# A change to a kernel

A Trainium2 kernel in raw Bass for eight cores. Each change is traced through the code before it is run; then its result is given, and at the end why.

## The inputs

From the reference program:

~~~python
D_MODEL = 1024
BATCH = 16
SEQ = 2048
DEPTH = 2
N_META = 16
HEAD_DIM = 64
N_Q_HEADS = D_MODEL // HEAD_DIM
N_KV_HEADS = N_Q_HEADS // 4
GQA_GROUP = N_Q_HEADS // N_KV_HEADS
WINDOW = 128
BLOCK = 128
POOL_WINDOWS = (2, 4, 8, 16)
N_POOL_GROUPS = len(POOL_WINDOWS)
POOL_GROUP_DIM = D_MODEL // N_POOL_GROUPS
D_FF = ((8 * D_MODEL // 3 + 255) // 256) * 256
N_MIXERS = 2
N_ATTN_LAYERS = (DEPTH + 1) // N_MIXERS
N_POOL_LAYERS = DEPTH // N_MIXERS
QKV_DIM = (N_Q_HEADS + 2 * N_KV_HEADS) * HEAD_DIM
RMS_EPS = 1e-6
NEG_INF = -1e30
kernel_name = 'hybrid_window_gqa_multiscale_pool_macaron'
def setup_inputs(seed: int = 0) -> dict:
    key = jax.random.key(seed)
    ks = jax.random.split(key, 16)
    nrm = jax.random.normal
    f32 = jnp.float32
    return {
        'x': nrm(ks[0], (BATCH, SEQ, D_MODEL), f32),
        'meta_tokens': nrm(ks[1], (N_META, D_MODEL), f32),
        'ffn_norm': 1.0 + 0.02 * nrm(ks[2], (DEPTH, 2, D_MODEL), f32),
        'w_gate_up': nrm(ks[3], (DEPTH, 2, D_MODEL, 2 * D_FF), f32) * D_MODEL ** -0.5,
        'w_down': nrm(ks[4], (DEPTH, 2, D_FF, D_MODEL), f32) * D_FF ** -0.5,
        'mixer_norm': 1.0 + 0.02 * nrm(ks[5], (DEPTH, D_MODEL), f32),
        'w_qkv': nrm(ks[6], (N_ATTN_LAYERS, D_MODEL, QKV_DIM), f32) * D_MODEL ** -0.5,
        'q_norm': 1.0 + 0.02 * nrm(ks[7], (N_ATTN_LAYERS, HEAD_DIM), f32),
        'k_norm': 1.0 + 0.02 * nrm(ks[8], (N_ATTN_LAYERS, HEAD_DIM), f32),
        'sink_logit': nrm(ks[9], (N_ATTN_LAYERS, N_Q_HEADS), f32),
        'w_o': nrm(ks[10], (N_ATTN_LAYERS, N_Q_HEADS * HEAD_DIM, D_MODEL), f32) * (N_Q_HEADS * HEAD_DIM) ** -0.5,
        'w_pool_in': nrm(ks[11], (N_POOL_LAYERS, D_MODEL, D_MODEL), f32) * D_MODEL ** -0.5,
        'w_pool_group': nrm(ks[12], (N_POOL_LAYERS, N_POOL_GROUPS, POOL_GROUP_DIM, POOL_GROUP_DIM), f32) * POOL_GROUP_DIM ** -0.5,
        'pool_scale': 1.0 + 0.02 * nrm(ks[13], (N_POOL_LAYERS, D_MODEL), f32),
        'w_pool_out': nrm(ks[14], (N_POOL_LAYERS, D_MODEL, D_MODEL), f32) * D_MODEL ** -0.5,
    }
~~~

## The kernel

This version passes the check below. Parts that the changes do not touch are left out, as marked.

~~~python
import numpy as np
from contextlib import ExitStack
import concourse.bass as bass
import concourse.mybir as mybir
from concourse.bass_utils import run_bass_kernel_spmd
F32 = mybir.dt.float32
BF16 = mybir.dt.bfloat16
AF = mybir.ActivationFunctionType
ALU = mybir.AluOpType
AX = mybir.AxisListType
D = 1024
SEQ = 2048
NM = 16
L = SEQ + NM
KC = 8
NJ = 22
EPS = 1e-6
# ... lines 18 to 21 left out
    def __init__(self, name, lo=None, hi=None, grp=None, excl=False):
# ... lines 23 to 28 left out
        self.lo = lo
        self.hi = hi
        self.ov = []
class Op:
    __slots__ = ("idx", "eng", "thr", "fn", "dur", "deps", "sem", "inc", "nbytes", "val", "end", "done", "tag")
    def __init__(self, idx, eng, thr, fn, dur, deps, sem, inc, nbytes):
        self.idx = idx
        self.eng = eng
        self.thr = thr
        self.fn = fn
        self.dur = dur
        self.deps = deps
        self.sem = sem
        self.inc = inc
        self.nbytes = nbytes
# ... lines 44 to 50 stand in the diff
    def __init__(self):
        self.ops = []
        self.tag = ""
        self.bufs = []
        self.semkeys = []
    def buf(self, name, lo=None, size=None, grp=None, excl=False):
        b = Buf(name, lo, None if lo is None else lo + size, grp, excl)
        if lo is not None:
            for o in self.bufs:
                if o.lo < b.hi and b.lo < o.hi and (grp is None or o.grp != grp):
                    o.ov.append(b)
                    b.ov.append(o)
            self.bufs.append(b)
        return b
    def _add(self, eng, thr, fn, dur, reads, writes, sem, inc, nbytes, also):
# ... lines 66 to 83 left out
        op = Op(idx, eng, thr, fn, dur, deps, sem, inc, nbytes)
# ... lines 85 to 95 left out
    def op(self, eng, thr, fn, dur, reads=(), writes=(), also=False):
        return self._add(eng, thr, fn, dur, reads, writes, eng, 1, 0, also)
    def dma(self, eng, thr, semkey, items, nbytes, reads=(), writes=()):
        if semkey not in self.semkeys:
            self.semkeys.append(semkey)
        dur = (0.6 if eng == "pool" else 0.06) * len(items)
        return self._add(eng, thr, items, dur, reads, writes, semkey, 16 * len(items), nbytes, False)
# ... lines 103 to 167 left out
    def emit(self, order, block, semobj, last):
        ops = self.ops
        def run(e, h):
            known = {}
            for o in order[e]:
# ... lines 173 to 183 left out
                if o.nbytes:
                    for dst, src in o.fn:
                        h.dma_start(out=dst, in_=src).then_inc(semobj[o.sem], 16)
# ... lines 187 to 194 left out
        def _(h):
            run("pe", h)
        @block.scalar
        def _(h):
            run("act", h)
        @block.vector
        def _(h):
            run("dve", h)
        @block.gpsimd
        def _(h):
# ... lines 205 to 207 left out
def t_dve(n):
    return 0.16 + n / 960.0
def t_act(n):
    return 0.2 + n / 1200.0
KS = 4
JS = [(0, 4), (4, 8), (8, 12), (12, 17), (17, 22)]
U0 = [(0, 400), (400, 384), (784, 256)]
U1 = [(1040, 512), (1552, 512)]
# ... lines 216 to 224 stand in the diff
        return nc.dram_tensor(name, list(shape), F32, kind="ExternalInput").ap()
    xT = din("xT", [2, 128, KC, L])
    wgu = din("wgu", [4, 128, NJ, 2048])
    wd = din("wd", [4, 128, KC, NJ * 128])
    cst_d = din("cst", [128, 208])
# ... lines 230 to 234 left out
    wq_d = din("wq", [128, KC, D])
# ... lines 236 to 244 left out
    R = Rec()
    with ExitStack() as st:
        ent = st.enter_context
        TOT = 220928
        sb = ent(nc.sbuf_tensor("sb", [128, TOT // 4], F32))
        ps = ent(nc.psum_tensor("ps", [128, 8, 512], F32))
        def carve(off, nbytes, dt=F32):
            a = sb[:, off // 4:(off + nbytes) // 4]
            return a.bitcast(BF16) if dt == BF16 else a
        class Area:
            def __init__(self, base):
                self.at = base
            def take(self, nbytes, dt=F32):
                off = self.at
                self.at += (nbytes + 31) // 32 * 32
                assert self.at <= TOT, (self.at, TOT)
                return off, carve(off, nbytes, dt)
        ar = Area(0)
        _, CST = ar.take(832)
        _, IDF = ar.take(512)
        _, IDB = ar.take(256, BF16)
        _, ONE = ar.take(256, BF16)
        gains = CST[:, 0:48].rearrange("p (g k) -> p g k", k=KC)
# ... lines 268 to 273 left out
        nhalf = CST[:, 139:140]
        invc = CST[:, 140:204].rearrange("p (g e) -> p g e", e=16)
        Bc = R.buf("cst")
        BPS = [R.buf("ps%d" % i, excl=True) for i in range(8)]
        XNo, XN = ar.take(KC * 1040 * 2, BF16)
        ACo, AC = ar.take(NJ * 1040 * 2, BF16)
        NW = 5
# ... lines 281 to 297 stand in the diff
        rot = {}
        def nxt(key, n):
            v = rot.get(key, 0)
            rot[key] = (v + 1) % n
            return v
        HB = {}
        def h_new(stage, s, t0, t1):
            e = (t0, t1, [R.buf("h") for _ in range(KC)])
            HB.setdefault((stage, s), []).append(e)
            return e[2]
        def h_bufs(stage, s, t0, t1, m=None):
            if stage < 0:
                return []
            out = []
            got = 0
            for a, b, bufs in HB[(stage, s)]:
                if a < t1 and t0 < b:
                    got += min(b, t1) - max(a, t0)
                    out += bufs if m is None else [bufs[m]]
            assert got == t1 - t0, (stage, s, t0, t1, got)
            return out
        def h_ap(stage, s, t0, t1):
# ... lines 320 to 339 stand in the diff
            blk = [(min(i * m, n - m), m) for i in range(nb)]
            i = nxt("rr", 2)
            ra, bra = RA[i]
            rb, brb = RB[i]
            def mm(h):
                for j, (a, w) in enumerate(blk):
                    for k in range(kc):
                        ins = h.matmul(ps[:w, bk, 508 + j:509 + j], lhsT=Sv[:, k, a:a + w], rhs=ONE[:, 0:1], start=(k == 0), stop=(k == kc - 1))
                return ins
            R.op("pe", thr, mm, 0.09 * nb * kc, reads=[bsq, Bc], writes=[BPS[bk]])
            R.op("dve", thr, lambda h: h.tensor_scalar(out=ra[:m, 0:nb], in0=ps[:m, bk, 508:508 + nb], scalar1=1.0 / D, scalar2=EPS, op0=ALU.mult, op1=ALU.add),
                 0.2, reads=[BPS[bk]], writes=[bra])
            R.op("pool", thr, lambda h: h.tensor_tensor(out=rb[:m, 0:nb], in0=ra[:m, 0:nb], in1=nhalf[:m, :].to_broadcast([m, nb]), op=ALU.pow),
                 0.6 + 0.15 * nb, reads=[bra, Bc], writes=[brb])
            def mt(h):
                for j, (a, w) in enumerate(blk):
# ... lines 356 to 361 stand in the diff
            nt = sum(n for _, n in tiles)
            subs = subtiles(tiles)
            XV = XN[:, 0:KC * nt].rearrange("p (k t) -> p k t", k=KC)
            AV = AC[:, 0:NJ * nt].rearrange("p (j t) -> p j t", j=NJ)
            kx = ("x", nt)
            if kx not in XNB:
                XNB[kx] = [R.buf("xn", XNo, KC * 1040 * 2, "xn%d" % nt) for _ in subs]
                ACB[kx] = [[R.buf("ac", ACo + 2 * (j * nt + a - t0), 2 * n, "ac%d" % nt) for a, n in tiles] for j in range(NJ)]
# ... lines 370 to 391 stand in the diff
                w = nxt("w", NW)
                Wv = Wt[w][1][:, 0:2048].rearrange("p (g k c) -> p g k c", g=2, k=KC)
                R.dma("pool", "W", "w%d" % w, [(Wt[w][1][:, 0:2048], wgu[f, :, j, :])], 128 * 2048 * 4, reads=[H1[1][1]] if first and j == 1 else [H1[4][1]] if first and j == 2 else [], writes=[BW[w]])
                for ti, (a, n) in enumerate(tiles):
                    pg = nxt("gu", 2)
                    for g in range(2):
                        for k0 in range(0, KC, KS):
                            def mm(h, g=g, pg=pg, a=a, n=n, Wv=Wv, k0=k0):
                                for k in range(k0, k0 + KS):
                                    ins = h.matmul(ps[:, 2 * pg + g, :n], lhsT=Wv[:, g, k, :], rhs=XV[:, k, a - t0:a - t0 + n], start=(k == 0), stop=(k == KC - 1))
                                return ins
                            R.op("pe", "F", mm, t_pe(*[n] * KS), reads=[BW[w]] + xbufs(a, n), writes=[BPS[2 * pg + g]])
                    t = nxt("t", NT)
                    T = Tt[t][1]
                    R.op("act", "F", lambda h, pg=pg, n=n, T=T: h.activation(out=T[:, :n], in_=ps[:, 2 * pg, :n], func=AF.Tanh, scale=0.5),
                         t_act(n), reads=[BPS[2 * pg]], writes=[BT[t]])
                    R.op("dve", "F", lambda h, pg=pg, n=n, T=T: h.scalar_tensor_tensor(out=T[:, :n], in0=T[:, :n], scalar=1.0, in1=ps[:, 2 * pg, :n], op0=ALU.add, op1=ALU.mult),
                         t_dve(n), reads=[BT[t], BPS[2 * pg]], writes=[BT[t]])
                    R.op("dve", "F", lambda h, pg=pg, n=n, T=T, j=j, a=a: h.tensor_tensor(out=AV[:, j, a - t0:a - t0 + n], in0=T[:, :n], in1=ps[:, 2 * pg + 1, :n], op=ALU.mult),
                         t_dve(n), reads=[BT[t], BPS[2 * pg + 1]], writes=[ACB[kx][j][ti]])
            hb = h_new(dst, s, t0, t0 + nt)
            for m in range(KC):
# ... lines 414 to 420 stand in the diff
                    bk = nxt("dn", 3)
                    for j0, j1 in JS:
                        def mm(h, j0=j0, j1=j1, bk=bk, a=a, n=n, Wv=Wv):
                            for j in range(j0, j1):
                                ins = h.matmul(ps[:, bk, :n], lhsT=Wv[:, j, :], rhs=AV[:, j, a - t0:a - t0 + n], start=(j == 0), stop=(j == NJ - 1))
                            return ins
                        R.op("pe", "F", mm, t_pe(*[n] * (j1 - j0)), reads=[BW[w]] + [ACB[kx][j][ti] for j in range(j0, j1)], writes=[BPS[bk]])
                    R.op("dve", "F", lambda h, bk=bk, a=a, n=n, Rv=Rv: h.scalar_tensor_tensor(
# ... lines 429 to 437 stand in the diff
            return a, R.buf(name, off, nbytes)
        Ko, Kt = am.take(2 * L * 2, BF16)
        Kt = Kt.rearrange("p (r t) -> p r t", r=2)
        Vo, Vt = am.take(17 * 512, BF16)
        Vt = Vt.rearrange("p (b r x d) -> p b r x d", b=17, r=2, x=2)
# ... lines 443 to 445 left out
        QKV0 = am.at
        BK = [R.buf("K%d" % b, Ko, 4 * L, "K") for b in range(17)]
        BV = [R.buf("V%d" % b, Vo, 17 * 512, "V") for b in range(17)]
        aq = Area(QKV0)
        WQ, BWQ = mtake(aq, "wq", 16384, BF16)
        WQ = WQ.rearrange("p (k c) -> p k c", k=KC)
        WKV, BWKV = mtake(aq, "wkv", 8192, BF16)
# ... lines 453 to 460 stand in the diff
        KN = [mtake(aq, "kn%d" % i, 1024) for i in range(2)]
        QS = [mtake(aq, "qs%d" % i, 2048, BF16) for i in range(2)]
        CX = [mtake(aq, "cx%d" % i, 128) for i in range(2)]
        CY = [mtake(aq, "cy%d" % i, 128) for i in range(2)]
        at = Area(QKV0)
        WO, BWO = mtake(at, "wo", 16384, BF16)
        WO = WO.rearrange("p (k c) -> p k c", k=KC)
        NABS, Btab = mtake(at, "nabs", 1536)
        NABS = NABS.rearrange("p (r a) -> p r a", r=3)
        BM0, Bbm0 = mtake(at, "bm0", 512)
        BMM, Bbmm = mtake(at, "bmm", 64)
        NB0, Bnb0 = mtake(at, "nb0", 64)
        QT = [mtake(at, "qt%d" % i, 2048, BF16) for i in range(2)]
        TM = [mtake(at, "tm%d" % i, 6144) for i in range(2)]
        TMM, BTMM = mtake(at, "tmm", 2048)
        PT = [mtake(at, "pt%d" % i, 3072, BF16) for i in range(4)]
        PM = [mtake(at, "pm%d" % i, 1024, BF16) for i in range(2)]
# ... lines 478 to 489 stand in the diff
                R.op("dve", "M", lambda h: h.memset(Vm, 0.0), 0.3, writes=[BVm])
            blocks = [(0, 16)] + [(16 + 128 * i, 128) for i in range(16)]
            def qkv(b):
                ks, nk = blocks[b]
                i = b % 2
                hq, bhq = HQ[i]
                Hb = hq[:, 0:KC * nk].rearrange("p (k t) -> p k t", k=KC)
# ... lines 497 to 518 stand in the diff
                            ins = h.matmul(ps[:nk, bk, :], lhsT=xv[:, k, :], rhs=W_[:, k, c0:c0 + 512], start=(k == 0), stop=(k == KC - 1))
                        return ins
                    R.op("pe", "M", mm, t_pe(*[512] * 8), reads=[bxq, bw], writes=[BPS[bk]])
                    R.op("act", "M", lambda h, bk=bk, r0=r0: h.activation(out=raw[:nk, r0:r0 + 512], in_=ps[:nk, bk, :], func=AF.Copy),
                         t_act(512), reads=[BPS[bk]], writes=[braw], also=bk < 6)
                yield
# ... lines 525 to 534 stand in the diff
                kn, bkn = KN[i]
                qn, bqn = QN[i]
# ... lines 537 to 544 stand in the diff
                qs, bqs = QS[i]
                qv = qs[:, 0:8 * nk]
                def mk(h):
                    for r in range(2):
                        ins = h.transpose(ps[:, 6, 128 * r:128 * r + nk], kn[:nk, 128 * r:128 * r + 128], IDF[:nk, :nk])
                    return ins
                R.op("pe", "M", mk, 0.6, reads=[bkn, Bc], writes=[BPS[6]])
                tb = ps[:, 7, :].bitcast(BF16)
                def mq(h):
                    for c in range(8):
                        ins = h.transpose(tb[:, 128 * c:128 * c + nk], qn[:nk, 128 * c:128 * c + 128], IDB[:nk, :nk])
# ... lines 556 to 563 left out
                if b == 0:
                    for r in range(2):
                        for x in range(2):
                            lo = 64 * x
# ... lines 568 to 629 left out
                    def mm(h, bks=bks, kks=kks, nk=nk):
                        for x in range(2):
                            ins = h.matmul(ps[:nk, bks[x], :W], lhsT=Kt[64 * x:64 * x + 64, p, kks:kks + nk], rhs=qv[64 * x:64 * x + 64, p * W:p * W + W], start=True, stop=True)
                        return ins
# ... lines 634 to 662 left out
                    def mm(h, r=r, kb=kb, last=last):
                        for bk in (6, 7):
                            for x in range(2):
                                kv = 2 * p + x
                                if r == 0:
                                    w = (Vm if bk == 6 else ONE[:, 0:64])[32 * kv:32 * kv + 32, :]
                                    ins = h.matmul(ps[64 * x:64 * x + 64, bk, :W], lhsT=w, rhs=pm[32 * kv:32 * kv + 32, :W], start=True, stop=False,
                                                   tile_position=(32 * kv, 64 * x))
                                else:
                                    nk = blocks[kb][1]
                                    w = Vt[:nk, kb, p, x, :] if bk == 6 else ONE[:nk, 0:64]
                                    pt = PT[o["pt"][x]][0]
                                    ins = h.matmul(ps[64 * x:64 * x + 64, bk, :W], lhsT=w, rhs=pt[:nk, (r - 1) * 512:(r - 1) * 512 + W], start=False, stop=last,
                                                   tile_position=(0, 64 * x))
                        return ins
                    R.op("pe", "M", mm, t_pe(W, W) + 0.2, reads=[BVm, bpm, Bc] if r == 0 else [BV[kb], Bc] + [PT[i][1] for i in o["pt"]], writes=[BPS[6], BPS[7]])
                    o["next"] = r + 1
            def pv_out(o):
                W = 4 * o["nq"]
                ri = nxt("rd", 2)
                rd, brd = RD[ri]
# ... lines 684 to 691 left out
            def fin(o, ri):
                b, nq, p = o["b"], o["nq"], o["p"]
                W = 4 * nq
                rd, brd = RD[ri]
                g0 = 0 if b == 0 else (b - 1) // 2 * 256 + 16
                ng = 16 if b == 0 else 256
                ov = OT[:, 0:8 * ng].rearrange("p (c t) -> p c t", c=8)
                a0 = blocks[b][0] - g0
                od, bod = OD[ri]
                first_o = p == 0 and (b == 0 or b % 2 == 1)
                R.op("dve", "M", lambda h: h.tensor_tensor(
                    out=ov[:, 4 * p:4 * p + 4, a0:a0 + nq], in0=od[:, :W].rearrange("p (g a) -> p g a", g=4), in1=rd[:, :W].rearrange("p (g a) -> p g a", g=4), op=ALU.mult),
                    t_dve(W), reads=[bod, brd], writes=[BOT], also=not first_o)
                if p == 1 and b % 2 == 0:
                    oproj(g0, ng, ov)
# ... lines 707 to 713 stand in the diff
                    def mm(h, m=m, bk=bk):
                        for c in range(8):
                            ins = h.matmul(ps[:, bk, :ng], lhsT=WO[:, c, 128 * m:128 * m + 128], rhs=ov[:, c, :], start=(c == 0), stop=(c == 7))
                        return ins
# ... lines 718 to 724 stand in the diff
            for qb, p in work:
                cur = scores(qb, p, prev)
                if fins is not None:
                    fin(*fins)
                fins = None
# ... lines 730 to 737 left out
        ap_ = Area(MIX)
        WI, BWI = mtake(ap_, "wi", 16384, BF16)
        WI = WI.rearrange("p (k c) -> p k c", k=KC)
        WP, BWP = mtake(ap_, "wp", 16384, BF16)
        WP = WP.rearrange("p (k c) -> p k c", k=KC)
# ... lines 743 to 755 stand in the diff
        WT, BWT = mtake(aw, "wt", 16384, BF16)
        WT = WT.rearrange("p (k c) -> p k c", k=KC)
        WG, BWG = mtake(aw, "wg", 4096, BF16)
        WG = WG.rearrange("p (k c) -> p k c", k=KC)
        SC, BSC = mtake(aw, "sc", 4096)
        def poolmix(s):
            src, dst = 3, 4
# ... lines 763 to 767 left out
            for m in range(KC):
                for gg in range(2):
                    bk = 4 + nxt("p", 4)
                    def mm(h, m=m, gg=gg, bk=bk):
                        for g2 in range(2):
                            g = 2 * gg + g2
                            for kk in range(2):
                                ins = h.matmul(ps[:, bk, 256 * g2:256 * g2 + 256], lhsT=WT[:, 2 * g + kk, 128 * m:128 * m + 128], rhs=WG[:, 2 * g + kk, :],
                                               start=(kk == 0), stop=(kk == 1))
                        return ins
# ... lines 778 to 802 stand in the diff
                    hw = 1 << g
                    ui = ch % 2
                    U, bu = UU[ui]
                    bk = 4 + nxt("p", 4)
                    def mm(h, ch=ch, bk=bk, n=n, Xv=Xv):
                        for k in range(KC):
                            ins = h.matmul(ps[:, bk, :n], lhsT=WI[:, k, 128 * ch:128 * ch + 128], rhs=Xv[:, k, :], start=(k == 0), stop=(k == KC - 1))
                        return ins
# ... lines 811 to 818 left out
                    cur, bcur = U, bu
# ... lines 820 to 822 left out
                    while w_ <= hw:
                        T, bt = TT[lv % 2]
                        ln -= w_
                        R.op("dve", "M", lambda h, cur=cur, T=T, w_=w_, ln=ln: h.tensor_tensor(out=T[:, 0:ln], in0=cur[:, 0:ln], in1=cur[:, w_:w_ + ln], op=ALU.add),
                             t_dve(ln), reads=[bcur], writes=[bt])
                        cur, bcur = T, bt
                        w_ *= 2
# ... lines 830 to 836 stand in the diff
                        R.op("dve", "M", lambda h, U=U, ch=ch, hw=hw, Pv=Pv: h.tensor_tensor(out=Pv[:, ch, 0:hw], in0=PS_[:, 0:hw], in1=U[:, 8:8 + hw], op=ALU.subtract),
                             0.15, reads=[BPSM, bu], writes=[BPL[ch]])
                    if o1 == L and hw > 1:
                        nr = hw - 1
                        tb = no - nr
                        R.op("dve", "M", lambda h, cur=cur, g=g, hw=hw, nr=nr, tb=tb: h.tensor_tensor(out=PS_[:, 0:nr], in0=cur[:, 8 + tb - hw:8 + tb - hw + nr], in1=invc[:, g, 8:8 + nr], op=ALU.mult),
                             0.15, reads=[bcur, Bc], writes=[BPSM])
# ... lines 844 to 846 left out
                for m in range(KC):
                    ri = nxt("pr", 6)
                    rv, brv = PR[ri]
                    R.dma("sp", "ML", "pr%d" % ri, [(rv[:, 0:no], h_ap(src, s, o0, o1)[:, m, :])], 128 * no * 4, reads=h_bufs(src, s, o0, o1, m), writes=[brv])
                    bk = 4 + nxt("p", 4)
                    def mm(h, m=m, bk=bk, no=no, Pv=Pv):
                        for c in range(8):
                            ins = h.matmul(ps[:, bk, :no], lhsT=WP[:, c, 128 * m:128 * m + 128], rhs=Pv[:, c, :], start=(c == 0), stop=(c == 7))
                        return ins
# ... lines 856 to 862 stand in the diff
            for tiles in ((U0L if f == 3 else U0), U1):
                ffn_unit(s, f, tiles, src, dst)
        ffn(0, 0)
        ffn(1, 0)
        attention(0, True)
# ... lines 868 to 880 left out
        sems = {k: ent(nc.semaphore("s_" + k)) for k in ["pe", "act", "dve", "pool", "sp"]}
# ... lines 882 to 967 left out
    for core in range(8):
# ... lines 969 to 977 left out
    res = run_bass_kernel_spmd(nc, in_maps, core_ids=list(range(8)))
    out = np.empty((16, SEQ, D), f)
    for core in range(8):
# ... lines 981 to 983 left out
~~~

## The check

Each version is built for the chip and then run in the instruction-level simulator with its race detector on. The run must end, and the outputs must be finite and agree with the reference within bounds. A version can fail by a data race, a semaphore race, a deadlock, NaN or inf, wrong values, a read of memory that it has not written, or a refusal by the build. The simulator fills memory that was never written with NaN and refuses most reads of bytes that still belong to an earlier tile. The race detector takes semaphore waits and drains, with what follows from them, as order. Queue order serves between TensorE's matmuls and transposes, except in the row-tile case below; on another engine it does not order a compute instruction's write after an earlier compute instruction's read, whatever the distance. It also counts as data races, when nothing orders them, two engines on one PSUM bank and 32-partition quadrant, reads included; two matmuls from different row tiles of one tiling mode into one bank and quadrant; and two Pool instructions in which different Q7 cores both read or both write the same 16 partitions, the cores being counted from each operand's start partition. A wait on an engine's compute instruction covers its earlier compute instructions. Most reads of SBUF or PSUM bytes last written under another tensor's name are refused, padding included.

## Change 1, to the kernel above

~~~diff
--- before.py
+++ after.py
@@ -44,7 +44,7 @@
         self.val = None
         self.end = None
         self.done = False
-PRIO = {"C": 0, "MW": 1, "MQ": 1, "ML": 1, "MS": 2, "M": 3, "N": 4, "NL": 5, "R": 6, "S": 7, "W": 8, "F": 9}
+PRIO = {"C": 0, "Q": 5, "MW": 1, "MQ": 1, "MT": 4, "ML": 1, "MS": 2, "M": 3, "N": 4, "NL": 5, "R": 6, "S": 7, "W": 8, "F": 9}
 SEMLAT = 0.15
 LEAD = {("dve", "F"): 0.3, ("act", "F"): 0.3}
 class Rec:
@@ -216,9 +216,11 @@
 U0L = [(16, 512), (528, 512)]
 def subtiles(tiles):
     t0 = tiles[0][0]
-    n = sum(x for _, x in tiles)
-    s = 208 if n == 1040 else 256
-    return [(t0 + i, s) for i in range(0, n, s)]
+    if t0 == 0:
+        return [(0, 144), (144, 256), (400, 256), (656, 256), (912, 128)]
+    return [(t0 + i, 256) for i in range(0, 1024, 256)]
+def blocks_of(t0, t1):
+    return [(b, a, n) for b, a, n in [(0, 0, 16)] + [(i + 1, 16 + 128 * i, 128) for i in range(16)] if t0 <= a < t1]
 def build_program(ffns=4):
     nc = bass.Bass("TRN2", target_bir_lowering=False, dynamic_dma_scratch_size=8192)
     def din(name, shape):
@@ -281,17 +283,26 @@
         Wt = [ar.take(5632, BF16) for _ in range(NW)]
         NR = 3
         Rt = [ar.take(4160) for _ in range(NR)]
-        HNs = [(ar.take(8192)[1], R.buf("hn")) for _ in range(2)]
+        HN = (ar.take(8192)[1], R.buf("hn"))
         NT = 2
         Tt = [ar.take(2048) for _ in range(NT)]
-        SQo, SQ = ar.take(4096, BF16)
-        _, SA = ar.take(2048)
+        SQo, SQ = ar.take(4160, BF16)
+        FA = (ar.take(4160)[1], R.buf("fa"))
+        FS = [(ar.take(2080, BF16)[1], R.buf("fs")) for _ in range(2)]
+        MC, RC, BRC = {}, {}, {}
+        for k in range(5):
+            for s_ in range(2):
+                x = ar.take(136)[1]
+                MC[(k, s_)], RC[(k, s_)] = x[:, 0:17], x[:, 17:34]
+                BRC[(k, s_)] = [R.buf("rc") for _ in range(17)]
         RA = [(ar.take(32)[1], R.buf("ra")) for _ in range(2)]
         RB = [(ar.take(32)[1], R.buf("rb")) for _ in range(2)]
         BW = [R.buf("w%d" % i) for i in range(NW)]
         BR = [R.buf("r%d" % i) for i in range(NR)]
+        Rt.append((SQo, carve(SQo, 4160)))
+        BR.append(R.buf("r3", SQo, 4160))
         BT = [R.buf("t%d" % i) for i in range(NT)]
-        BSQ, BSA = R.buf("sq"), R.buf("sa")
+        BSQ = R.buf("sq", SQo, 4160)
         XNB = {}
         ACB = {}
         MIX = ar.at
@@ -320,20 +331,61 @@
             return xT[s, :, :, t0:t1] if stage < 0 else hd[stage][s][:, :, t0:t1]
         H1 = [(carve(MIX + 12288 * i, 8192), R.buf("h1_%d" % i, MIX + 12288 * i, 8192)) for i in range(5)]
         S1 = [(carve(MIX + 12288 * i + 8192, 4096, BF16), R.buf("s1_%d" % i, MIX + 12288 * i + 8192, 4096)) for i in range(5)]
-        H1[0] = HNs[1]
+        H1[0] = HN
         for i in range(5):
-            Hv = H1[i][0][:, 0:KC * 208].rearrange("p (k t) -> p k t", k=KC)
-            R.dma("sp", "C", "h1_%d" % i, [(Hv, xT[0, :, :, 208 * i:208 * i + 208])], 128 * KC * 208 * 4, writes=[H1[i][1]])
+            a, n = subtiles(U0)[i]
+            Hv = H1[i][0][:, 0:KC * n].rearrange("p (k t) -> p k t", k=KC)
+            R.dma("sp", "C", "h1_%d" % i, [(Hv, xT[0, :, :, a:a + n])], 128 * KC * n * 4, writes=[H1[i][1]])
             if i == 0:
                 R.dma("sp", "C", "cst", [(CST, cst_d), (IDF, idn_d)], 150000, writes=[Bc])
         R.op("dve", "C", lambda h: h.memset(ONE, 1.0), 0.2, writes=[Bc], also=True)
         R.op("act", "C", lambda h: h.activation(out=SQ[:, 0:8], in_=ONE[:, 0:8], func=AF.Tanh), 1.5, reads=[Bc], writes=[BSQ])
         R.op("dve", "C", lambda h: h.tensor_copy(out=IDB, in_=IDF), 0.2, reads=[Bc], writes=[Bc])
-        def add_chunks(Sv, n, thr, bsq, sa, bsa):
-            av = sa[:, 0:2 * n].rearrange("p (k t) -> p k t", k=2)
-            for o, x, y, rd, wr, m in ((av, Sv[:, 0:2, :], Sv[:, 2:4, :], [bsq], bsa, 2 * n), (av, av, Sv[:, 4:6, :], [bsq, bsa], bsa, 2 * n),
-                                       (av, av, Sv[:, 6:8, :], [bsq, bsa], bsa, 2 * n), (Sv[:, 0, :], av[:, 0, :], av[:, 1, :], [bsa], bsq, n)):
-                R.op("pool", thr, lambda h, o=o, x=x, y=y: h.tensor_tensor(out=o, in0=x, in1=y, op=ALU.add), 0.3 + m * 0.0019, reads=rd, writes=[wr])
+        def stats(key, t0, t1, acc, bacc, bk, thr):
+            bl = blocks_of(t0, t1)
+            mc, rc, brc = MC[key], RC[key], [BRC[key][b] for b, _, _ in bl]
+            def mm(h):
+                for i, (b, a, n) in enumerate(bl):
+                    ins = h.matmul(ps[:n, bk, 500 + i:501 + i], lhsT=acc[:, a - t0:a - t0 + n], rhs=ONE[:, 0:1], start=True, stop=True)
+                return ins
+            R.op("pe", thr, mm, 0.07 * len(bl) + 0.1, reads=[bacc, Bc], writes=[BPS[bk]])
+            for i0, i1 in ([(0, 1)] if bl[0][2] == 16 else []) + [(sum(x[2] == 16 for x in bl), len(bl))]:
+                if i0 < i1:
+                    n, b = bl[i0][2], bl[i0][0]
+                    R.op("dve", thr, lambda h, i0=i0, i1=i1, n=n, b=b: h.tensor_scalar(
+                        out=mc[:n, b:b + i1 - i0], in0=ps[:n, bk, 500 + i0:500 + i1], scalar1=1.0 / D, scalar2=EPS, op0=ALU.mult, op1=ALU.add),
+                        0.2, reads=[BPS[bk]], writes=brc[i0:i1])
+                    R.op("pool", thr, lambda h, i0=i0, i1=i1, n=n, b=b: h.tensor_tensor(
+                        out=rc[:n, b:b + i1 - i0], in0=mc[:n, b:b + i1 - i0], in1=nhalf[:n, :].to_broadcast([n, i1 - i0]), op=ALU.pow),
+                        0.6 + 0.17 * (i1 - i0), reads=brc[i0:i1] + [Bc], writes=brc[i0:i1])
+        def square_add(m, src, bsrc, n, acc, ring, name, thr):
+            a_, ba = acc
+            if m == 0:
+                R.op("act", thr, lambda h: h.activation(out=a_[:, :n], in_=src, func=AF.Square), t_act(n), reads=[bsrc], writes=[ba])
+                return None
+            q_, bq = ring[nxt(name, 2)]
+            R.op("act", thr, lambda h: h.activation(out=q_[:, :n], in_=src, func=AF.Square), t_act(n), reads=[bsrc], writes=[bq])
+            o_, bo = (a_, ba) if m < KC - 1 else (q_, bq)
+            R.op("pool", thr, lambda h: h.tensor_tensor(out=o_[:, :n], in0=a_[:, :n], in1=q_[:, :n], op=ALU.add), 0.25 + 0.00145 * n, reads=[ba, bq], writes=[bo])
+            return q_, bq
+        def rows(key, t0, t1, bk, thr):
+            rc = RC[key]
+            todo = []
+            at = 0
+            for b, a, n in blocks_of(0, L):
+                if a < t1 and t0 < a + n:
+                    lo = max(0, t0 - a) // 32 * 32
+                    hi = min(n, t1 - a)
+                    todo.append((b, lo, hi, at))
+                    if not at:
+                        skip = t0 - (a + lo)
+                    at += hi - lo
+            def mt(h):
+                for b, lo, hi, at in todo:
+                    ins = h.transpose(ps[:, bk, at:at + hi - lo], rc[lo:hi, b:b + 1].to_broadcast([hi - lo, 128]), IDF[lo:hi, lo:hi])
+                return ins
+            R.op("pe", thr, mt, 0.22 * len(todo), reads=[BRC[key][x[0]] for x in todo] + [Bc], writes=[BPS[bk]])
+            return skip
         def rms_rows(Sv, n, bk, thr, bsq, kc=1):
             nb = -(-n // 128)
             m = -(-n // nb)
@@ -356,6 +408,7 @@
                     ins = h.transpose(ps[:, bk, a:a + w], rb[:w, j:j + 1].to_broadcast([w, 128]), IDF[:w, :w])
                 return ins
             R.op("pe", thr, mt, 0.25 * nb, reads=[brb, Bc], writes=[BPS[bk]])
+        late = []
         def ffn_unit(s, f, tiles, src, dst):
             t0 = tiles[0][0]
             R.tag = "ffn%d.%d.%d" % (s, f, t0 > 600)
@@ -370,22 +423,24 @@
             bx = XNB[kx]
             first = (s, f, t0) == (0, 0, 0)
             for i, (a, n) in enumerate(subs):
-                hi = i if first else nxt("hn", 2)
-                (hn, bhn), (sq, bsq), nb = (HNs[hi], (SQ, BSQ), 3) if not first else (H1[i], S1[i], 3 + 4 * (i % 2))
+                (hn, bhn), (sq, bsq), nb = (HN, (SQ, BSQ), 3) if not first else (H1[i], S1[i], 3 + 4 * (i % 2))
                 Hv = hn[:, 0:KC * n].rearrange("p (k t) -> p k t", k=KC)
                 Sv = sq[:, 0:KC * n].rearrange("p (k t) -> p k t", k=KC)
                 if not first:
-                    R.dma("sp", "NL", "hn%d" % hi, [(Hv, h_ap(src, s, a, a + n))], 128 * KC * n * 4, reads=h_bufs(src, s, a, a + n), writes=[bhn])
-                for q in range(2):
-                    R.op("act", "N", lambda h, Hv=Hv, Sv=Sv, q=q: h.activation(out=Sv[:, 4 * q:4 * q + 4, :], in_=Hv[:, 4 * q:4 * q + 4, :], func=AF.Square),
-                         t_act(4 * n), reads=[bhn], writes=[bsq], also=q > 0)
-                if not first:
-                    add_chunks(Sv, n, "N", bsq, SA, BSA)
-                rms_rows(Sv, n, nb, "N", bsq, KC if first else 1)
+                    R.dma("sp", "NL", "hn", [(Hv, h_ap(src, s, a, a + n))], 128 * KC * n * 4, reads=h_bufs(src, s, a, a + n), writes=[bhn])
+                if src < 0:
+                    for q in range(2):
+                        R.op("act", "N", lambda h, Hv=Hv, Sv=Sv, q=q: h.activation(out=Sv[:, 4 * q:4 * q + 4, :], in_=Hv[:, 4 * q:4 * q + 4, :], func=AF.Square),
+                             t_act(4 * n), reads=[bhn], writes=[bsq], also=q > 0)
+                    rms_rows(Sv, n, nb, "N", bsq, KC)
+                else:
+                    rows((src, s), a, a + n, nb, "N")
                 for k in range(KC):
                     R.op("dve", "N", lambda h, k=k, a=a, n=n, Hv=Hv, nb=nb: h.scalar_tensor_tensor(
                         out=XV[:, k, a - t0:a - t0 + n], in0=Hv[:, k, :], scalar=gains[:, f, k:k + 1], in1=ps[:, nb, :n], op0=ALU.mult, op1=ALU.mult),
                         t_dve(n), reads=[bhn, BPS[nb], Bc], writes=[bx[i]], also=k > 0)
+            if late:
+                late.pop()()
             def xbufs(a, n):
                 return [bx[i] for i, (c, m) in enumerate(subs) if c < a + n and a < c + m]
             for j in range(NJ):
@@ -414,7 +469,7 @@
                 w = nxt("w", NW)
                 Wv = Wt[w][1][:, 0:2816].rearrange("p (j c) -> p j c", j=NJ)
                 R.dma("pool", "W", "w%d" % w, [(Wt[w][1][:, 0:2816], wd[f, :, m, :])], 128 * 2816 * 4, writes=[BW[w]])
-                r = nxt("r", NR)
+                r = nxt("r", NR if src < 0 else NR + 1)
                 Rv = Rt[r][1][:, 0:nt]
                 R.dma("sp", "R", "rl%d" % r, [(Rv, h_ap(src, s, t0, t0 + nt)[:, m, :])], 128 * nt * 4, reads=h_bufs(src, s, t0, t0 + nt, m), writes=[BR[r]])
                 for ti, (a, n) in enumerate(tiles):
@@ -429,9 +484,13 @@
                         out=Rv[:, a - t0:a - t0 + n], in0=ps[:, bk, :n], scalar=0.25, in1=Rv[:, a - t0:a - t0 + n], op0=ALU.mult, op1=ALU.add),
                         t_dve(n), reads=[BPS[bk], BR[r]], writes=[BR[r]], also=ti > 0)
                 if dst < 5:
+                    acc = square_add(m, Rv, BR[r], nt, FA, FS, "fs", "Q")
+                if dst < 5:
                     R.dma("sp", "S", "rs%d" % r, [(hd[dst][s][:, m, t0:t0 + nt], Rv)], 128 * nt * 4, reads=[BR[r]], writes=[hb[m]])
                 else:
                     R.dma("sp", "S", "rs%d" % r, [(outT[s, :, m, t0 - NM:t0 - NM + nt], Rv)], 128 * nt * 4, reads=[BR[r]], writes=[hb[m]])
+            if dst < 5:
+                late.append(lambda: stats((dst, s), t0, t0 + nt, *acc, 3, "Q"))
         am = Area(MIX)
         def mtake(area, name, nbytes, dt=F32):
             off, a = area.take(nbytes, dt)
@@ -453,8 +512,6 @@
         WKV = WKV.rearrange("p (k c) -> p k c", k=KC)
         HQ = [mtake(aq, "hq%d" % i, KC * 128 * 4) for i in range(2)]
         RAW = [mtake(aq, "raw%d" % i, 6144) for i in range(2)]
-        QA, BQA = mtake(aq, "qa", 1024)
-        SB = [mtake(aq, "sb%d" % i, 2048, BF16) for i in range(2)]
         XQ = [mtake(aq, "xq%d" % i, 2048, BF16) for i in range(2)]
         SF, BSF = mtake(aq, "sf", 2560, BF16)
         QN = [mtake(aq, "qn%d" % i, 2048, BF16) for i in range(2)]
@@ -478,12 +535,14 @@
         RD = [mtake(at, "rd%d" % i, 2048) for i in range(2)]
         OD = [mtake(at, "od%d" % i, 2048) for i in range(2)]
         OT, BOT = mtake(at, "ot", 8 * 256 * 2, BF16)
-        RS = [mtake(at, "res%d" % i, 1024) for i in range(8)]
+        RS = [mtake(at, "res%d" % i, 1024) for i in range(6)]
+        OA = mtake(at, "oa", 1024)
+        OS = [mtake(at, "os%d" % i, 512, BF16) for i in range(2)]
         BQD = [[R.buf("qd") for _ in range(17)] for _ in range(2)]
         def attention(s, first):
             src, dst = 0, 1
             R.tag = "qkv%d" % s
-            R.dma("pool", "MW", "mwq", [(WQ, wq_d)], 128 * 8192 * 4, reads=[XNB[("x", 1040)][4]] if first else [], writes=[BWQ])
+            R.dma("pool", "MW", "mwq", [(WQ, wq_d)], 128 * 8192 * 4, writes=[BWQ])
             R.dma("pool", "MW", "mwkv", [(WKV, wkv_d)], 128 * 4096 * 4, writes=[BWKV])
             if first:
                 R.op("dve", "M", lambda h: h.memset(Km, 0.0), 0.3, writes=[BKm])
@@ -497,22 +556,15 @@
                 R.dma("sp", "ML", "hq%d" % i, [(Hb, h_ap(src, s, ks, ks + nk))], 128 * KC * nk * 4, reads=h_bufs(src, s, ks, ks + nk), writes=[bhq])
                 yield
                 raw, braw = RAW[i]
-                sb_, bsb = SB[i]
-                sv = sb_[:, 0:KC * nk].rearrange("p (k t) -> p k t", k=KC)
                 xq_, bxq = XQ[i]
                 xv = xq_[:, 0:KC * nk].rearrange("p (k t) -> p k t", k=KC)
-                R.op("act", "M", lambda h: h.activation(out=sv, in_=Hb, func=AF.Square), t_act(8 * nk), reads=[bhq], writes=[bsb])
                 R.op("dve", "M", lambda h: h.tensor_tensor(out=xv, in0=Hb, in1=gains[:, 4, :].rearrange("p (k o) -> p k o", o=1).to_broadcast([128, KC, nk]), op=ALU.mult),
                      t_dve(8 * nk), reads=[bhq, Bc], writes=[bxq])
-                add_chunks(sv, nk, "M", bsb, QA, BQA)
                 yield
-                R.op("pe", "M", lambda h: h.matmul(ps[:nk, 7, 0:1], lhsT=sv[:, 0, :], rhs=ONE[:, 0:1], start=True, stop=True), 0.1, reads=[bsb, Bc], writes=[BPS[7]])
                 cx, bcx = CX[i]
                 cy, bcy = CY[i]
-                R.op("dve", "M", lambda h: h.tensor_scalar(out=cx[:nk, 20:21], in0=ps[:nk, 7, 0:1], scalar1=1.0 / D, scalar2=EPS, op0=ALU.mult, op1=ALU.add),
-                     0.2, reads=[BPS[7]], writes=[bcx])
-                R.op("dve", "M", lambda h: h.tensor_scalar(out=cx[:nk, 21:22], in0=cx[:nk, 20:21], scalar1=64.0 * EPS, scalar2=None, op0=ALU.mult),
-                     0.2, reads=[bcx], writes=[bcx])
+                R.op("dve", "M", lambda h: h.tensor_scalar(out=cx[:nk, 20:21], in0=MC[(src, s)][:nk, b:b + 1], scalar1=64.0 * EPS, scalar2=None, op0=ALU.mult),
+                     0.2, reads=[BRC[(src, s)][b]], writes=[bcx])
                 for bk, W_, bw, c0, r0 in ((6, WKV, BWKV, 0, 1024), (4, WQ, BWQ, 0, 0), (5, WQ, BWQ, 512, 512)):
                     def mm(h, bk=bk, W_=W_, c0=c0):
                         for k in range(KC):
@@ -525,10 +577,10 @@
                 R.op("act", "M", lambda h: h.activation(out=SF[:nk, :], in_=raw[:nk, 0:1280], func=AF.Square), t_act(1280), reads=[braw], writes=[BSF])
                 R.op("dve", "M", lambda h: h.tensor_reduce(out=cx[:nk, 0:20], in_=SF[:nk, :].rearrange("p (h d) -> p h d", d=64), axis=AX.X, op=ALU.add),
                      t_dve(1280), reads=[BSF, bcx], writes=[bcx])
-                R.op("dve", "M", lambda h: h.tensor_scalar(out=cx[:nk, 0:20], in0=cx[:nk, 0:20], scalar1=cx[:nk, 21:22], scalar2=None, op0=ALU.add),
+                R.op("dve", "M", lambda h: h.tensor_scalar(out=cx[:nk, 0:20], in0=cx[:nk, 0:20], scalar1=cx[:nk, 20:21], scalar2=None, op0=ALU.add),
                      0.2, reads=[bcx], writes=[bcx])
-                R.op("pool", "M", lambda h: h.tensor_tensor(out=cy[:nk, 0:21], in0=cx[:nk, 0:21], in1=nhalf[:nk, :].to_broadcast([nk, 21]), op=ALU.pow),
-                     3.7, reads=[bcx, Bc], writes=[bcy])
+                R.op("pool", "M", lambda h: h.tensor_tensor(out=cy[:nk, 0:20], in0=cx[:nk, 0:20], in1=nhalf[:nk, :].to_broadcast([nk, 20]), op=ALU.pow),
+                     4.4, reads=[bcx, Bc], writes=[bcy])
                 yield
                 R.op("dve", "M", lambda h: h.tensor_tensor(out=cy[:nk, 0:20], in0=cy[:nk, 0:20], in1=cvec[:nk, :], op=ALU.mult),
                      0.2, reads=[bcy, Bc], writes=[bcy])
@@ -537,8 +589,8 @@
                 R.op("dve", "M", lambda h: h.tensor_tensor(out=kn[:nk, :].rearrange("p (h d) -> p h d", d=64), in0=raw[:nk, 1024:1280].rearrange("p (h d) -> p h d", d=64),
                                                            in1=cy[:nk, 16:20].rearrange("p (h o) -> p h o", o=1).to_broadcast([nk, 4, 64]), op=ALU.mult),
                      t_dve(256), reads=[braw, bcy], writes=[bkn])
-                R.op("act", "M", lambda h: h.activation(out=Vt[:nk, b, :, :, :].rearrange("p r x d -> p (r x d)"), in_=raw[:nk, 1280:1536], func=AF.Identity, scale=cy[:nk, 20:21]),
-                     t_act(256) + 0.1, reads=[braw, bcy], writes=[BV[b]])
+                R.op("act", "M", lambda h: h.activation(out=Vt[:nk, b, :, :, :].rearrange("p r x d -> p (r x d)"), in_=raw[:nk, 1280:1536], func=AF.Identity, scale=RC[(src, s)][:nk, b:b + 1]),
+                     t_act(256) + 0.1, reads=[braw, BRC[(src, s)][b]], writes=[BV[b]])
                 R.op("dve", "M", lambda h: h.tensor_tensor(out=qn[:nk, :].rearrange("p (h d) -> p h d", d=64), in0=raw[:nk, 0:1024].rearrange("p (h d) -> p h d", d=64),
                                                            in1=cy[:nk, 0:16].rearrange("p (h o) -> p h o", o=1).to_broadcast([nk, 16, 64]), op=ALU.mult),
                      t_dve(1024), reads=[braw, bcy], writes=[bqn])
@@ -707,7 +759,7 @@
             def oproj(g0, ng, ov):
                 hb = h_new(dst, s, g0, g0 + ng)
                 for m in range(KC):
-                    ri = nxt("res", 8)
+                    ri = nxt("res", 6)
                     rv, brv = RS[ri]
                     R.dma("sp", "ML", "res%d" % ri, [(rv[:, 0:ng], h_ap(src, s, g0, g0 + ng)[:, m, :])], 128 * ng * 4, reads=h_bufs(src, s, g0, g0 + ng, m), writes=[brv])
                     bk = 4 + nxt("s", 2)
@@ -718,7 +770,9 @@
                     R.op("pe", "M", mm, t_pe(*[ng] * 8), reads=[BWO, BOT], writes=[BPS[bk]])
                     R.op("dve", "M", lambda h, bk=bk, rv=rv: h.tensor_tensor(out=rv[:, 0:ng], in0=ps[:, bk, :ng], in1=rv[:, 0:ng], op=ALU.add),
                          t_dve(ng), reads=[BPS[bk], brv], writes=[brv])
+                    acc = square_add(m, rv[:, 0:ng], brv, ng, OA, OS, "os", "MT")
                     R.dma("sp", "MS", "ress%d" % ri, [(hd[dst][s][:, m, g0:g0 + ng], rv[:, 0:ng])], 128 * ng * 4, reads=[brv], writes=[hb[m]])
+                stats((dst, s), g0, g0 + ng, *acc, 4 + nxt("s", 2), "MT")
             work = [(qb, p) for qb in range(-1, 16) for p in range(2)]
             prev = None
             fins = None
@@ -743,13 +797,13 @@
         tmpo = ap_.at
         HP, BHP = mtake(ap_, "hp", KC * 430 * 4)
         XP, BXP = mtake(ap_, "xp", KC * 430 * 2, BF16)
-        SP_, BSP = mtake(ap_, "sp", KC * 430 * 2, BF16)
         PLo, PL = ap_.take(KC * 414 * 2, BF16)
         BPL = [R.buf("pl%d" % i, PLo, KC * 414 * 2, "PL") for i in range(KC)]
         UU = [mtake(ap_, "u%d" % i, 1792) for i in range(2)]
         TT = [mtake(ap_, "tt%d" % i, 1792) for i in range(2)]
         PR = [mtake(ap_, "pr%d" % i, 1664) for i in range(6)]
-        PA, BPA = mtake(ap_, "pa", 3456)
+        PA = mtake(ap_, "pa", 1600)
+        PQ = [mtake(ap_, "pq%d" % i, 800, BF16) for i in range(2)]
         PS_, BPSM = mtake(ap_, "psm", 128)
         print(ap_.at, at.at, aq.at)
         aw = Area(tmpo)
@@ -778,25 +832,20 @@
                     R.op("pe", "M", mm, t_pe(*[256] * 4), reads=[BWT, BWG], writes=[BPS[bk]])
                     R.op("dve", "M", lambda h, m=m, gg=gg, bk=bk: h.tensor_tensor(out=WI[:, m, 512 * gg:512 * gg + 512], in0=ps[:, bk, :], in1=SC[:, 512 * gg:512 * gg + 512], op=ALU.mult),
                          t_dve(512), reads=[BPS[bk], BSC], writes=[BWI], also=m + gg > 0)
-            outs = [(0, 413), (413, 826), (826, 1239), (1239, 1652), (1652, 2064)]
+            outs = [(0, 272), (272, 656), (656, 1040), (1040, 1424), (1424, 1808), (1808, 2064)]
             for o0, o1 in outs:
                 no = o1 - o0
                 i0, i1 = max(0, o0 - 8), min(L, o1 + 8)
                 n = i1 - i0
                 Hv = HP[:, 0:KC * n].rearrange("p (k t) -> p k t", k=KC)
-                Sv = SP_[:, 0:KC * n].rearrange("p (k t) -> p k t", k=KC)
                 Xv = XP[:, 0:KC * n].rearrange("p (k t) -> p k t", k=KC)
                 Pv = PL[:, 0:KC * no].rearrange("p (k t) -> p k t", k=KC)
                 R.dma("sp", "ML", "hp", [(Hv, h_ap(src, s, i0, i1))], 128 * KC * n * 4, reads=h_bufs(src, s, i0, i1), writes=[BHP])
-                for q in range(4):
-                    R.op("act", "M", lambda h, q=q, Hv=Hv, Sv=Sv: h.activation(out=Sv[:, 2 * q:2 * q + 2, :], in_=Hv[:, 2 * q:2 * q + 2, :], func=AF.Square),
-                         t_act(2 * n), reads=[BHP], writes=[BSP], also=q > 0)
                 bk = 4 + nxt("p", 4)
-                add_chunks(Sv, n, "M", BSP, PA, BPA)
-                rms_rows(Sv, n, bk, "M", BSP)
+                sk = rows((src, s), i0, i1, bk, "M")
                 for k in range(KC):
-                    R.op("dve", "M", lambda h, k=k, n=n, Hv=Hv, Xv=Xv, bk=bk: h.scalar_tensor_tensor(
-                        out=Xv[:, k, :], in0=Hv[:, k, :], scalar=gains[:, 5, k:k + 1], in1=ps[:, bk, :n], op0=ALU.mult, op1=ALU.mult),
+                    R.op("dve", "M", lambda h, k=k, n=n, Hv=Hv, Xv=Xv, bk=bk, sk=sk: h.scalar_tensor_tensor(
+                        out=Xv[:, k, :], in0=Hv[:, k, :], scalar=gains[:, 5, k:k + 1], in1=ps[:, bk, sk:sk + n], op0=ALU.mult, op1=ALU.mult),
                         t_dve(n), reads=[BHP, BPS[bk], Bc], writes=[BXP], also=k > 0)
                 for ch in range(KC):
                     g = ch // 2
@@ -830,7 +879,7 @@
                         lv += 1
                     R.op("dve", "M", lambda h, cur=cur, U=U, ch=ch, hw=hw, no=no, Pv=Pv: h.scalar_tensor_tensor(
                         out=Pv[:, ch, :], in0=cur[:, 8 - hw:8 - hw + no], scalar=0.5 / hw, in1=U[:, 8:8 + no], op0=ALU.mult, op1=ALU.subtract),
-                        t_dve(no), reads=[bcur, bu, BSP], writes=[BPL[ch]])
+                        t_dve(no), reads=[bcur, bu], writes=[BPL[ch]])
                     if o0 == 0:
                         R.op("dve", "M", lambda h, cur=cur, g=g, hw=hw: h.tensor_tensor(out=PS_[:, 0:hw], in0=cur[:, 8 - hw:8], in1=invc[:, g, 0:hw], op=ALU.mult),
                              0.15, reads=[bcur, Bc], writes=[BPSM])
@@ -856,7 +905,9 @@
                     R.op("pe", "M", mm, t_pe(*[no] * 8), reads=[BWP] + BPL, writes=[BPS[bk]])
                     R.op("dve", "M", lambda h, bk=bk, rv=rv, no=no: h.tensor_tensor(out=rv[:, 0:no], in0=ps[:, bk, :no], in1=rv[:, 0:no], op=ALU.add),
                          t_dve(no), reads=[BPS[bk], brv], writes=[brv])
+                    acc = square_add(m, rv[:, 0:no], brv, no, PA, PQ, "pq", "MT")
                     R.dma("sp", "MS", "prs%d" % ri, [(hd[dst][s][:, m, o0:o1], rv[:, 0:no])], 128 * no * 4, reads=[brv], writes=[hb[m]])
+                stats((dst, s), o0, o1, *acc, 4 + nxt("p", 4), "MT")
         def ffn(s, f):
             src = (-1, 1, 2, 4)[f]
             dst = (0, 2, 3, 5)[f]
~~~

### Trace

1. The diff, hunk by hunk.
- PRIO: new keys "Q", "MT".
- `subtiles`: new cuts at block boundaries; new `blocks_of`.
- Main area: one `HN`, `SA` removed, new `FA`, `FS`, `MC`/`RC`/`BRC`; `Rt[3]` aliases `SQ`.
- Prologue loads use the new subtiles; `add_chunks` gives way to `stats`, `square_add`, `rows`.
- `late` list; `ffn_unit` calls `rows` into bank 3 when `src >= 0`; deferred `stats` into bank 3.
- Ring "r" grows to 4; `square_add` in the down loop.
- `QA`, `SB` removed; `RS` cut to 6; `OA`, `OS` added; WQ load loses a read dependency.
- `qkv` reads `MC`, `RC`; `cx`, `cy` lose a column.
- `oproj`: `square_add`, `stats` in banks 4 and 5.
- Pool mixer: `SP_` removed, `PA` cut to 1600 bytes, `PQ` added, new `outs`, `rows` with `sk`, `stats` in banks 4 to 7.

2. Subtiles. The first list sums to 144+256+256+256+128 = 1040; the largest needs 8·256·4 = 8192 bytes in `H1` and 4096 in `S1`, both exact. `rms_rows` gives (nb, m) = (2, 72), (2, 128), (1, 128). Columns 508 and 509 lie beyond the transposed 256. `U0L` gives 16, 272, 528, 784.

3. Space. Removed from the main area: 8192 + 2048 = 10240. Added: 64 + 4160 + 2·2080 + 10·160 = 9984. `MIX` moves down 256 bytes. The `at` area loses 2048 and gains 1024 + 1024; `aq` and `ap_` shrink. No `assert self.at <= TOT` is newly met.

4. Ring "r". Units with `src < 0` step modulo 3; 32 steps leave index 2 at most, valid modulo 4. `Rt[3]` and `BSQ` are declared with the same range `SQo, 4160` and no group, so `buf` links them. Slot 3 gets keys "rl3" and "rs3", registered by `dma`. Semaphore creation from `semkeys` is left out.

5. `square_add`, m = 0..7. m = 0 writes fp32 `FA` and returns None. m = 1..6 write the bf16 ring slot and Pool adds into `FA`. m = 7 writes the sum into `q_` and returns it, so `acc` is bf16, matching `rhs=ONE[:, 0:1]`. Widths: 1040 in `FA`/`FS`, 256 in `OA`/`OS`, 384 against 400 in `PA`/`PQ`. All Pool operands are SBUF starting at partition 0, so each core keeps its own partitions.

6. `stats`. Unit (0, 1040): blocks 0..8, columns 500..508, ranges (0,1) and (1,9). Unit (1040, 2064): blocks 9..16, range (0,8). `oproj` group (0,16): (0,1) only, as (1,1) is skipped. Pool outs end on block edges: 272, 656, 1040, 1424, 1808, 2064. Each matmul has `start=True, stop=True`, and a start clears bits only, so earlier columns remain readable. Contraction is over 128 rows for all, one row tile.

7. Is a deferred `stats` recorded before its first reader? Each unit pops what `late` holds after its norm loop and, if `dst < 5`, appends at its end, so `late` holds at most one entry; the lambda's `acc` belongs to that call's frame. `FS` is not rewritten before the pop, as the next down loop comes later. Printed order: `ffn(0,0)` U1 pops U0; `ffn(1,0)` U0 pops (0,0) U1; then `attention(0, True)` reads key (0,0), fully recorded. The (0,1) U1 entry waits for the next unit. The order after line 867 is left out; nothing is concluded from it.

8. Removed read on the WQ load. `BWQ` comes from `mtake` with an offset and overlaps the `H1`/`S1` buffers above `MIX`, so `buf` links them. The body of `_add` that uses `ov` is left out. The old read was on `XNB[...][4]`; the readers of `H1` remain recorded by name.

9. `qkv`. `cx[:nk, 20:21]` is 64·EPS·MC, the value that column 21 held before, and the add now reads column 20. `pow` covers columns 0..19, all written by the reduce. The V scale `RC[:nk, b]` is written by `stats` for 16 partitions at b = 0 and 128 otherwise, under `BRC[b]`, which both new reads name.

10. `rows` in the FFN, bank 3. (0,144): todo (0,0,16,0), (1,0,128,16). (144,400): blocks 2, 3. (16,272): blocks 1, 2. Always lo = 0, and ignoring the skip is right as it is 0. Only the first trip mixes a 16-partition operand with a 128-partition one, both starting at partition 0.

11. `rows` in the pool mixer, by trip.
- (0,280): (0,0,16,0), (1,0,128,16), (2,0,128,144), (3,0,8,272); skip 0.
- (264,664): block 2 starts at 144, lo = 120//32·32 = 96: (2,96,128,0), then blocks 3, 4, 5 at 32, 160, 288, and (6,0,8,416); skip 264−240 = 24; total 424.
- (648,1048), (1032,1432), (1416,1816): the same shape.
- (1800,2064): (14,96,128,0), blocks 15, 16; total 288; skip 24.
`skip` is set only while `at` is 0, the first entry. `ps[:, bk, sk:sk + n]` spans 24..424, all written, within 512. The values line up.

12. Is the operand at partition 96 legal? `rc[96:128, b:b+1]` and `IDF[96:128, 96:128]` start at the same partition. The Trainium skill, "TensorE: Matmul & The Clock Gate", states that the tile position must match the operands' start partitions, at 0, 32, 64 or 96. The passing code uses row 96 at kv = 3, there with an explicit `tile_position=(32 * kv, 64 * x)`. The new transpose passes none; how the builder derives it is not in the printed lines, so a refusal is not shown.

13. Do two row tiles write one bank unordered? In trip (264,664) the first transpose uses 32 rows from partition 96: row tile (96, ·) of the 32-row mode, output on all 128 partitions of bank `bk`. The last uses `rc[0:8]` and `IDF[0:8, 0:8]`: 8 rows from partition 0, which fits the 32-row mode at row 0, same 128 output partitions, same bank, columns 416..423. All five are issued inside one `mt`, one `R.op`; only the returned last `ins` can carry an increment, and no wait lies between them. The Trainium skill, "PSUM — Partial Sum Buffer", states that different row tiles may not access one bank at once, that software must synchronise them, and that disjoint columns of a bank and quadrant still collide. The check grants queue order between TensorE instructions except across row tiles of one tiling mode in one bank and quadrant. The three 128-row transposes in between are no wait. In the passing code the row tiles of the scores inside one `mm` go to separate banks `bks[x]`, and the r == 0 matmuls with different rows inside one `mm` write different quadrants 64·x. The new pair shares bank and all four quadrants: an unordered conflict, on four trips per sequence.

14. First pool trip: the 16-row and 8-row transposes both sit at row 0, one tile, so no conflict. The `U` halo lines 811 to 818 are left out; n = 400 fits `HP` (430) and `UU` (448).

15. Weighing. Space, shapes and values close on printed lines. A refusal at partition 96 would come first but rests on unseen builder behaviour; the order of `late` rests on unseen lines. The conflict of step 13 follows from printed lines on every schedule, first at `outs` (272, 656) of the first `poolmix`. The forecast is a data race between the row-96 and row-0 transposes in one PSUM bank.

Verdict before the run: it fails with a data race (chance of passing: 22 in 100).

### Result

The version failed with a data race.

~~~text
PsumBankConflict: PSUM bank conflict (core 0): PE WRITE(ps) and the earlier PE WRITE(ps) both use PSUM bank 6, partitions 0-31, and nothing orders them: the earlier instruction is PE instruction #14794 and engine PE is only synchronized with PE instructions through #14777. PSUM collision: two Tensor Engine matmuls from different row tiles (stationary operands at SBUF partitions 96 and 0, tiling mode 32x128) write the same PSUM bank quadrant (partitions 0-127 and 0-127) without ordering. The PE array runs different row tiles of one tiling mode concurrently; on trn2 this is NRT error 1004 (PSUM_COLLISION) at 4 or more fp32 columns per matmul and silently wrong sums at 1-2 columns.
Prior Instruction I-19127 :  PE Matmult out=[dt.float32@ps_set+3072:[[4096, 128], [1, 32]]] in=[dt.float32@sb_set+5302576:[[55232, 32], [1, 32]], dt.float32@sb_set+5334947:[[55232, 32], [0, 128]]] start_tensor_calc=True stop_tensor_calc=True is_transpose=True tile_size=(32, 128) tile_position=(96, 0) 
Current Instruction I-19131 :  PE Matmult out=[dt.float32@ps_set+3488:[[4096, 128], [1, 8]]] in=[dt.float32@sb_set+208:[[55232, 8], [1, 8]], dt.float32@sb_set+32679:[[55232, 8], [0, 128]]] start_tensor_calc=True stop_tensor_calc=True is_transpose=True tile_size=(32, 128) tile_position=(0, 0)  update:S[s_pe]++1
~~~

## Trying a fix

Step 13 of the trace found this fault. Instructions I-19127 and I-19131 are the 32-row transpose at partition 96 and the 8-row one at 0 in bank 6, `tile_size=(32, 128)` both. A repair must keep `rows` from using row tile 96 while its columns stay within 512.

~~~diff
--- before.py
+++ after.py
@@ -383,5 +383,8 @@
             def mt(h):
                 for b, lo, hi, at in todo:
-                    ins = h.transpose(ps[:, bk, at:at + hi - lo], rc[lo:hi, b:b + 1].to_broadcast([hi - lo, 128]), IDF[lo:hi, lo:hi])
+                    if lo:
+                        ins = h.matmul(ps[:, bk, at:at + hi - lo], lhsT=rc[:hi, b:b + 1].to_broadcast([hi, 128]), rhs=IDF[:hi, lo:hi], start=True, stop=True)
+                    else:
+                        ins = h.transpose(ps[:, bk, at:at + hi - lo], rc[:hi, b:b + 1].to_broadcast([hi, 128]), IDF[:hi, :hi])
                 return ins
             R.op("pe", thr, mt, 0.22 * len(todo), reads=[BRC[key][x[0]] for x in todo] + [Bc], writes=[BPS[bk]])
~~~

With `lo` at 96, `hi` is 128, so the matmul contracts all 128 written rows and `IDF[:128, 96:128]` selects rows 96 to 127. The 32 columns, the skip of 24 and the total of 424 stay. The 8-row transpose then shares its bank only with 128-row operations, as in the first pool trip, which raised no report. New risks are the build taking an fp32 matmul with a broadcast `lhsT`, and a fault later in the pool mixer that this one hid. Chance of passing: 77 in 100.

The patched version passed the check.

The pass confirms that the fp32 matmul with a broadcast `lhsT` builds, that its values agree, and that the check finds no further fault; the version was not run on a chip. The patch cures the fault, adds no wait and keeps the change. FFN calls always have `lo` = 0, so no other place needs mending. "as in the first pool trip" is inexact: that trip also has a 16-row transpose. "A repair must keep `rows` from using row tile 96" is too strict: a wait between the two transposes, or a separate bank for one of them, would also meet the rule.

## Why change 1 failed

The rule is in the message and in the Trainium skill, "PSUM — Partial Sum Buffer": different row tiles of one tiling mode must not write one bank and quadrant at once, and software must order them. Before the change, `rms_rows` transposed `rb[:w, ...]`, always from partition 0.

That page reports error 1004 on trn2 for such writes at 4 or more fp32 columns. Whether a chip raises it with three 128-row transposes between the pair is not shown (not run).

The trace in hindsight. Step 13 decided it, on the `todo` list of step 11, and both hold.

Step 4's "32 steps leave index 2 at most, valid modulo 4" holds: `ffn(0, 0)` and `ffn(1, 0)` are printed first, 4 units × 8 = 32 steps.

Step 12's doubt is settled: the build accepted partition 96 and derived the tile position from it. Steps 4, 7, 8 and 14 rested partly on left-out lines; the patched version keeps that code and passes, so the check finds nothing there. The trace named no second fault, and the run showed none.

To carry over. When a change slices a transpose or matmul operand so that it starts at partition 32, 64 or 96, list the other small-row TensorE writes into the same PSUM bank and quadrant. Two different row tiles of one tiling mode there need a wait or an explicit drain between them, separate banks or quadrants, or operands that all start at the same partition.
